# A change to a kernel

A Trainium2 kernel in raw Bass. Each change is traced through the code before it is run; then its result is given, and at the end why.

## The inputs

From the reference program:

~~~python
D_MODEL = 1024
BATCH = 1
SEQ = 512
DEPTH = 2
DEC_BATCH = 8
DEC_SEQ = 16
PAST_LEN = 1024
CHUNK = 64
N_META = 16
Q_BLOCK = 128
EPS = 1e-6
MLA_HEADS = 8
QK_NOPE = 64
QK_ROPE = 32
V_HEAD = 64
Q_LORA = 256
KV_LORA = 128
ROPE_THETA = 10000.0
HG_HEADS = 4
HG_DK = 128
HG_DV = 128
D_FF = 2816
CONV_W = 3
MLA_WIDTH = MLA_HEADS * V_HEAD
HG_KW = HG_HEADS * HG_DK
HG_WIDTH = HG_HEADS * HG_DV
MIX_WIDTH = MLA_WIDTH + HG_WIDTH
IN_WIDTH = Q_LORA + KV_LORA + QK_ROPE + 2 * HG_KW + 2 * HG_WIDTH
kernel_name = 'hymba_mla_hgrn2_convglu_stream_step'
_drawn_inputs = setup_inputs
def setup_inputs(seed: int = 0) -> dict:
    key = jax.random.key(seed)
    ks = jax.random.split(key, 26)
    f32 = jnp.float32
    def nrm(k, shape, scale=1.0):
        return jax.random.normal(k, shape, f32) * scale
    def gain(k, shape):
        return 1.0 + 0.05 * jax.random.normal(k, shape, f32)
    return {
        'x_prompt': nrm(ks[0], (BATCH, SEQ, D_MODEL)),
        'x_sample': nrm(ks[1], (DEC_BATCH, DEC_SEQ, D_MODEL)),
        'cache_kv_latent': nrm(ks[2], (DEPTH, DEC_BATCH, PAST_LEN, KV_LORA)),
        'cache_k_rope': nrm(ks[3], (DEPTH, DEC_BATCH, PAST_LEN, QK_ROPE)),
        'state_hgrn': nrm(ks[4], (DEPTH, DEC_BATCH, HG_HEADS, HG_DK, HG_DV), 0.5),
        'state_ffn_conv': nrm(ks[5], (DEPTH, DEC_BATCH, CONV_W - 1, D_FF)),
        'meta_tokens': nrm(ks[6], (N_META, D_MODEL)),
        'w_in': nrm(ks[7], (DEPTH, D_MODEL, IN_WIDTH), D_MODEL ** -0.5),
        'norm_mix_pre': gain(ks[8], (DEPTH, D_MODEL)),
        'norm_mix_post': gain(ks[9], (DEPTH, D_MODEL)),
        'q_norm': gain(ks[10], (DEPTH, Q_LORA)),
        'kv_norm': gain(ks[11], (DEPTH, KV_LORA)),
        'w_uq': nrm(ks[12], (DEPTH, Q_LORA, MLA_HEADS * (QK_NOPE + QK_ROPE)), Q_LORA ** -0.5),
        'w_uk': nrm(ks[13], (DEPTH, KV_LORA, MLA_HEADS, QK_NOPE), KV_LORA ** -0.5),
        'w_uv': nrm(ks[14], (DEPTH, KV_LORA, MLA_HEADS, V_HEAD), KV_LORA ** -0.5),
        'hg_lower_bounds': 1.0 + 0.1 * jax.random.normal(ks[15], (DEPTH, HG_KW), f32),
        'hg_out_norm': gain(ks[16], (DEPTH, HG_DV)),
        'w_out': nrm(ks[17], (DEPTH, MIX_WIDTH, D_MODEL), MIX_WIDTH ** -0.5),
        'norm_ffn_pre': gain(ks[18], (DEPTH, D_MODEL)),
        'norm_ffn_post': gain(ks[19], (DEPTH, D_MODEL)),
        'w_ffn_up': nrm(ks[20], (DEPTH, D_MODEL, 2 * D_FF), D_MODEL ** -0.5),
        'ffn_conv_w': nrm(ks[21], (DEPTH, CONV_W, D_FF), CONV_W ** -0.5),
        'ffn_conv_b': nrm(ks[22], (DEPTH, D_FF), 0.01),
        'w_ffn_down': nrm(ks[23], (DEPTH, D_FF, D_MODEL), D_FF ** -0.5),
        'final_norm': gain(ks[24], (D_MODEL,)),
    }
def setup_inputs(seed=0):
    import zlib
    import numpy as np
    out = dict(_drawn_inputs(seed))
    spreads = {}
    factors = {'q_norm': 4.356, 'ffn_conv_b': 6.862}
    for name, (base, spread) in spreads.items():
        noise = np.random.default_rng([zlib.crc32(name.encode()), seed]).standard_normal(out[name].shape)
        drawn = base * np.exp(spread * noise) if base else spread * noise
        out[name] = __import__('jax').numpy.asarray(drawn.astype(out[name].dtype))
    for name, factor in factors.items():
        out[name] = (out[name] * factor).astype(out[name].dtype)
    return out
~~~

## The kernel

This version passes the check below. Parts that the changes do not touch are left out, as marked.

~~~python
from contextlib import ExitStack
import numpy as np
import concourse.bass as bass
from concourse import mybir
F32 = mybir.dt.float32
F32R = mybir.dt.float32r
U8 = mybir.dt.uint8
BF16 = mybir.dt.bfloat16
ALU = mybir.AluOpType
ACT = mybir.ActivationFunctionType
AX_X = mybir.AxisListType.X
P = 128
D = 1024
KD = D // P
DEPTH = 2
META = 16
SEQ = 512
DB, DT = 8, 16
SAMP = DB * DT
PT = META + SEQ
T = PT + SAMP
# ... lines 22 to 25 left out
HM, NOPE, ROPE, VH = 8, 64, 32, 64
QL, KL = 256, 128
HG = 4
FF = 2816
KF = FF // P
FH = KF // 2
# ... lines 32 to 36 left out
W_PIECE = 1024
N_IN, N_UQ, N_OUT, N_UP, N_DOWN = 20, 2, KD, 2 * FH, FH
PIECES = N_IN + N_UQ + N_OUT + 2 * (N_UP + N_DOWN)
P_UQ = N_IN
P_OUT = P_UQ + N_UQ
P_UP = [P_OUT + N_OUT, P_OUT + N_OUT + N_UP + N_DOWN]
P_DOWN = [p + N_UP for p in P_UP]
RAW, SPL = 2, 3
T_HG = 4
# ... lines 46 to 54 left out
def build(nc, a):
# ... lines 56 to 59 left out
    with ctx:
        def S(name):
            if name not in sems:
                sems[name] = ctx.enter_context(nc.semaphore(name))
            return sems[name]
        X = sb(ctx, "X", [P, KD, T])
        Y = sb(ctx, "Y", [P, KD, T])
        Hh = sb(ctx, "Hh", [P, KD, T], F32R)
        Hl = sb(ctx, "Hl", [P, KD, T], F32R)
        wraw = sb(ctx, "wraw", [P, RAW, W_PIECE])
        whi = sb(ctx, "whi", [P, SPL, W_PIECE], F32R)
        wlo = sb(ctx, "wlo", [P, SPL, W_PIECE], F32R)
# ... lines 72 to 79 left out
        zero = sb(ctx, "zero", [P, 1])
# ... lines 81 to 83 left out
        acc = sb(ctx, "acc", [P, T])
        sq = sb(ctx, "sq", [P, 2, T])
        R = sb(ctx, "R", [P, T])
        R2 = sb(ctx, "R2", [P, T])
        tmp = sb(ctx, "tmp", [P, 2, T])
# ... lines 89 to 97 left out
        DE = sb(hg, "DE", [P, 2, T])
        Z = sb(hg, "Z", [P, 2, T])
# ... lines 100 to 111 left out
        vt = sb(pr, "vt", [P, 5, HM * VH])
# ... lines 113 to 125 left out
        def qpe(b):
            return (acc, R)[b // 4][64:96, P * (b % 4):P * (b % 4) + P]
# ... lines 128 to 131 left out
        gh = sb(ff, "gh", [P, FH, T], F32R)
        gl = sb(ff, "gl", [P, FH, T], F32R)
# ... lines 134 to 138 left out
        def pb(name):
            return ctx.enter_context(nc.psum_tensor(name, [P, 1024], F32))
# ... lines 141 to 146 left out
        def samples(ap, w=DT):
# ... lines 148 to 151 left out
        def squares(n):
            l, i = divmod(n, N_NORM)
# ... lines 154 to 157 left out
        for n in range(DEPTH * N_NORM + 1):
            for _ in range(NORM_SQ[n % N_NORM]):
# ... lines 160 to 169 left out
        def piece_end(g):
            l, p = divmod(g, PIECES)
            if p < N_IN:
                return "tile", l * TILES + p + 1
            if p < P_OUT:
                return "tile", l * TILES + T_UQ + 4 * (p - P_UQ) + 4
            if p < P_UP[0]:
                return "tile", l * TILES + T_OUT + p - P_OUT + 1
            for hf in range(2):
                if P_UP[hf] <= p < P_DOWN[hf]:
                    return "tile", l * TILES + T_UP[hf] + p - P_UP[hf] + 1
                if P_DOWN[hf] <= p < P_DOWN[hf] + N_DOWN:
                    i = p - P_DOWN[hf]
# ... lines 183 to 188 stand in the diff
            return R2[:, 0:PT] if u % 4 == 3 else Pp_[:, u % 4, :]
        def unit_keys(j):
            return META + P * (j + 1)
        def sub_halves(t, m):
            v = t[:, 0:T] if m <= 8 else t[:, META:PT]
            v = v.rearrange("p (b m) -> p b m", m=2 * m)
            nb = v.shape[1]
            return v[:, :, 0:m], v[:, :, m:2 * m], v[:, :, m - 1:m].broadcast_to([P, nb, m])
        def span(t, m):
            return t[:, 0:T] if m <= 8 else t[:, META:PT]
        def hq(h): return Y[:, 4 * (h % 2) + 0, :]
        def hk(h): return Y[:, 4 * (h % 2) + 1, :]
        def hG(h): return Y[:, 4 * (h % 2) + 2, :]
        def hv(h): return Y[:, 4 * (h % 2) + 3, :]
        N_CONST = 6
        def outer(n):
            l, i = divmod(n, N_NORM)
            return 4 * l + (0 if i == 0 else i - N_MIXPOST + 1)
        def inner(n):
            l, i = divmod(n, N_NORM)
# ... lines 209 to 211 left out
        def _(sp):
# ... lines 213 to 216 left out
            for g in range(DEPTH * PIECES):
                if g % PIECES == P_OUT + 5:
                    l = g // PIECES
# ... lines 220 to 225 left out
                if g >= RAW:
                    sp.wait_ge(S("w_split"), g - RAW + 1)
                sp.dma_start(wraw[:, g % RAW, :], a["wstream"][g // PIECES, g % PIECES])\
                    .then_inc(S(f"w_in{g % RAW}"), 16)
# ... lines 230 to 235 left out
                        sp.dma_start(t_[:, :] if len(t_.shape) == 2 else t_[:, :, :], a[name]).then_inc(S("const"), 16)
        @block.gpsimd
# ... lines 238 to 244 stand in the diff
                    pool.tensor_tensor(X[:, k, :], X[:, k, :], tmp[:, k % 2, :], ALU.add).then_inc(S("x"), 1)
            def decay_state(l, h):
                n = l * HG + h
                pool.wait_ge(S("dec"), n + 1)
                pool.wait_ge(S("o"), n + 1)
# ... lines 250 to 257 stand in the diff
                        pool.wait_ge(S("ob_split"), (l + 1) * HG)
                else:
                    pool.wait_ge(S("s0_decayed"), (l + 1) * HG - 1)
                for h in heads:
                    tt = l * TILES + T_UQ + h
                    pool.wait_ge(S(f"evac{tt % 2}"), slot_use(tt))
                    pool.tensor_tensor(Y[64:96, h, :], Y[64:96, h, :], tmp[64:96, h % 2, :], ALU.add)\
                        .then_inc(S("rotated"), 1)
                    pool.wait_ge(S("rotated"), l * HM + h + 1)
            def split_out(l, heads):
                pool.wait_ge(S("tile"), l * TILES + T_UQ)
                for h in heads:
                    n = l * HG + h
                    pool.wait_ge(S("ob"), n + 1)
                    pool.tensor_tensor(Hh[:, 4 + h, :], ob[:, h, :], zero[:, 0:1].broadcast_to([P, T]), ALU.add)\
                        .then_inc(S("ob_hi"), 1)
                    pool.wait_ge(S("ob_hi"), n + 1)
                    pool.tensor_tensor(Hl[:, 4 + h, :], ob[:, h, :], Hh[:, 4 + h, :], ALU.subtract).then_inc(S("ob_split"), 1)
            def normalize(l):
                for u in range(1, NU):
                    n = unit_keys(UNITS[u][1])
# ... lines 279 to 320 stand in the diff
                return pe.matmul(out, lhsT, rhs, start=start, stop=stop, skip_group_check=True)
            def tr(out, in_):
                n = in_.shape[0]
                return pe.transpose(out, in_, ident[0:n, 0:n])
            def norm_sum(n, ps):
# ... lines 326 to 328 left out
                for x in range(2):
                    m = mm(ps[:, 512 * x:512 * x + HALF], ones[:, :], acc[:, HALF * x:HALF * x + HALF])
                m.then_inc(S("ssum"), 1)
            def square_sum(n, k):
# ... lines 333 to 335 left out
                elif k == 0:
# ... lines 337 to 345 left out
            def tile(tt, chunks, rh, rl, ready=None, part=None, after=None):
                lo, hi = part or (0, len(chunks))
                if lo == 0:
                    tile_free(tt)
                for i in range(lo, hi):
                    g, c, k = chunks[i]
                    pe.wait_ge(S("w_split"), g + 1)
                    if ready is not None:
                        ready(k)
                    wh, wl = whi[:, g % SPL, c:c + P], wlo[:, g % SPL, c:c + P]
# ... lines 356 to 364 left out
                    if c + P == W_PIECE and len(chunks) == FH and not last:
                        m.then_inc(S("w_mid"), 1)
                    if after is not None:
                        after(k)
            def head_tile(l, h, i):
                g = l * PIECES + T_HG + 4 * h + i
                tile(l * TILES + T_HG + 4 * h + i, [(g, k * P, k) for k in range(KD)], Hh, Hl)
            def level(l, h, lv):
                n = (l * HG + h) * LV + lv
                m = LEVELS[lv]
                if m:
                    pe.wait_ge(S("Z"), (l * HG + h) * (LV - 1) + lv + 1)
# ... lines 377 to 497 left out
            def sample_turn(l, b):
# ... lines 499 to 509 left out
                tr(WB[0:DT, 0:P], Ps[:, b % 2, PAST:PAST + DT]).then_inc(S("s_turned"), 1)
# ... lines 511 to 520 left out
            for l in range(DEPTH):
# ... lines 522 to 572 left out
                for i in range(5):
                    cs = slice(META + P * i, META + P * i + P) if i < 4 else slice(0, META)
                    if i == 4:
                        pe.wait_ge(S("vt"), 5 * l + 1)
# ... lines 577 to 580 left out
                pe.wait_ge(S("q_nope"), HM * (l + 1))
# ... lines 582 to 585 left out
                pe.wait_ge(S("vt"), 5 * (l + 1))
# ... lines 587 to 593 left out
                pe.wait_ge(S("vt"), 5 * (l + 1))
# ... lines 595 to 598 left out
                pe.wait_ge(S("rotated"), HM * (l + 1))
                pe.wait_ge(S("qpe"), 2 * (l + 1))
# ... lines 601 to 631 left out
                for hf in range(2):
                    for i in range(2 * FH):
                        tile(t0 + T_UP[hf] + i, [(g0 + P_UP[hf] + i, k * P, k) for k in range(KD)], Hh, Hl,
                             (lambda k: pe.wait_ge(S("hl"), l * SPLITS + KD + 2 + k + 1)) if hf == i == 0 else None,
                             after=(lambda k: square_sum(n0 + N_FFNPRE, k)) if hf == i == 0 else None)
                    for n in range(KD):
                        tile(t0 + T_DOWN[hf] + n,
                             [(g0 + P_DOWN[hf] + (FH * n + k) // 8, (FH * n + k) % 8 * P, k) for k in range(FH)], gh, gl,
                             (lambda k: pe.wait_ge(S("gl"), l * KF + hf * FH + k + 1)) if n == 0 else None)
                norm_sum(n0 + N_FFNPOST, WA)
            for k in range(KD):
                square_sum(DEPTH * N_NORM, k)
        @block.scalar
        def _(act):
            count, last = {}, []
            def did(ins, name, at=None):
                count[name] = at or count.get(name, 0) + 1
                last[:] = [name]
                ins.then_inc(S(name), 1)
# ... lines 651 to 653 left out
            def f(*args, **kw):
                prev()
                return act.activation(*args, **kw)
# ... lines 657 to 669 left out
            def rstd(n, ps, width, dst):
# ... lines 671 to 674 left out
                used, before = ("R_used", outer(n)) if dst is R else ("R2_used", inner(n))
# ... lines 676 to 679 left out
            def split_x(l, n, c_w, ready):
                for k in range(KD):
                    ready(k)
                    did(f(Hh[:, k, :], X[:, k, :], ACT.Copy, scale=cols[:, l, c_w + k:c_w + k + 1]), "hh")
                    square_x(n, k, X[:, k, :])
            def hi_part(n, dst, src):
                act.wait_ge(S("hf"), n + 1)
                did(f(dst, src, ACT.Copy), "hh")
            def take(tt, dst, src=None, func=ACT.Copy, **kw):
                act.wait_ge(S("tile"), tt + 1)
# ... lines 690 to 699 stand in the diff
                else:
# ... lines 701 to 706 stand in the diff
                for i, src in enumerate((DE[:, 0, :], DE[:, 1, :], kvn[:, :])):
# ... lines 708 to 716 stand in the diff
                act.wait_ge(S("kpe"), l + 1)
                act.dma_start(a["o_kpe"][l], kpe[64:96, :]).then_inc(S("out"), 16)
                def gates(h):
                    n, th = l * HG + h, t0 + T_HG + 4 * h
# ... lines 721 to 727 left out
                    did(f(tmp[:, 0, :], hq(h), ACT.Sigmoid), "sig")
                    did(f(tmp[:, 1, :], gate[:, h % 2, :], ACT.Sigmoid), "sig")
                    exp_table()
                    did(f(hG(h), hG(h), ACT.Ln, scale=lbs[:, l, 1, h:h + 1], bias=lbs[:, l, 0, h:h + 1]), "gl_")
                def q_nope(h):
# ... lines 733 to 738 stand in the diff
                    for lv in range(LV - 1):
# ... lines 740 to 753 stand in the diff
                        did(f(tok[0:META, 640:768], ps[0:META, 640:768], ACT.Copy), "tok")
                    if h + 1 < HG:
# ... lines 756 to 760 left out
                    did(f(sq[:, c % 2, META:PT], WA[:, 0:512], ACT.Square), "act")
                    did(f(sq[:, c % 2, 0:META], WA[:, 512:512 + META], ACT.Square), "act")
                    did(f(sq[:, c % 2, PT:T], WA[:, 640:640 + SAMP], ACT.Square), "sq")
# ... lines 764 to 770 left out
                        act.wait_ge(S(f"sst_out{(h - 1) % 2}"), 16 * (2 * l + (h - 1) // 2 + 1))
                        act.dma_start(S0[:, (h - 1) % 2, :], a["s0"][l, h + 1]).then_inc(S(f"s0_in{(h - 1) % 2}"), 16)
# ... lines 773 to 778 stand in the diff
                act.dma_start(KT[96:100, :, :], a["krows"]).then_inc(S("maskrows"), 16)
                act.wait_ge(S("ob"), l * HG + HG)
# ... lines 781 to 784 left out
                for p in range(HM // 2):
                    tt = t0 + T_UK + p
                    act.wait_ge(S("tile"), tt + 1)
                    did(f(two(KT[0:64, 2 * p, :], PT // 2), halves(G[tt % 2], PT // 2, 0, 64), ACT.Copy), "act")
                    evac(tt, f(two(KT[0:64, 2 * p + 1, :], PT // 2), halves(G[tt % 2], PT // 2, 64, P), ACT.Copy))
                act.wait_ge(S("ql_ps"), 2 * l + 2)
                did(f(ntok, WB[0:DT, :], ACT.Copy), "ntok")
                for u in range(NU + 3):
# ... lines 793 to 807 left out
                    if u >= 3:
# ... lines 809 to 814 left out
                        did(f(Pt[0:w, v % 2, 0:rows], (WB, G[1])[v % 2][0:w, 0:rows], ACT.Copy), "Pt")
                for b in range(DB + 1):
                    if b < DB:
# ... lines 818 to 823 left out
                        did(f(Ps[:, sl, PAST:PAST + DT], WB[:, 512 + DT * sl:512 + DT * sl + DT], ACT.Exp,
                          bias=ms[:, sl, 3:4], accum_out=ms[:, sl, 5:6]), "s_exp")
                    if b >= 1:
                        v = b - 1
                        for x in range(2):
# ... lines 829 to 831 left out
                            did(f(Pts[:, 512 * x:512 * x + 512], G[1][:, 512 * x:512 * x + 512], ACT.Copy), "s_Pt")
                        act.wait_ge(S("s_turned"), 3 * (l * DB + v + 1))
                        act.wait_ge(S("s_Pt"), 3 * (l * DB + v) + 2)
                        did(f(Pts[0:DT, 8 * P:9 * P], WB[0:DT, 0:P], ACT.Copy), "s_Pt")
                act.wait_ge(S("out"), 32 * (l + 1))
                for n in range(KD):
                    tt = t0 + T_OUT + n
                    c = squares(n0 + N_MIXPOST) + n
# ... lines 840 to 845 stand in the diff
                rstd(n0 + N_FFNPRE, WA, D, R)
# ... lines 847 to 867 stand in the diff
                            square_x(n0 + N_FFNPOST, n, Y[:, n, :])
                exp_table()
                rstd(n0 + N_FFNPOST, WA, D, R)
                act.dma_start(a["o_conv"][l], cout[:, :, :]).then_inc(S("conv_out"), 16)
                act.wait_ge(S("conv_out"), 16 * (l + 1))
            for k in range(KD):
                act.wait_ge(S("x"), (2 * DEPTH - 1) * KD + k + 1)
                square_x(DEPTH * N_NORM, k, X[:, k, :])
            rstd(DEPTH * N_NORM, WA, D, R)
            for k in range(KD):
                act.wait_ge(S("y_out"), k + 1)
                act.dma_start(a["o_y"][k], Y[:, k, :]).then_inc(S("out"), 16)
            act.wait_ge(S("out"), 16 * (2 * DEPTH + KD))
        @block.vector
        def _(dve):
            count, last = {}, []
            def did(ins, name, at=None):
                count[name] = at or count.get(name, 0) + 1
                last[:] = [name]
                ins.then_inc(S(name), 1)
# ... lines 888 to 895 left out
            tt_, ts, stt, cp = (op(k) for k in (dve.tensor_tensor, dve.tensor_scalar, dve.scalar_tensor_tensor,
# ... lines 897 to 908 left out
            did(tt_(lbs[:, 0, 0, :], cols[:, 0, C_LB1:C_LB1 + HG], cols[:, 0, C_LB0:C_LB0 + HG], ALU.subtract), "lbd")
            def add_square(n, k, first):
                c = squares(n) + k
                dve.wait_ge(S("sq"), c + 1)
                if first:
                    if sums(n):
                        dve.wait_ge(S("ssum"), sums(n))
                    did(cp(acc[:, :], sq[:, c % 2, :]), "sq_added")
                else:
                    did(tt_(acc[:, :], acc[:, :], sq[:, c % 2, :], ALU.add), "sq_added")
            def col(l, c):
                return cols[:, l, c:c + 1]
            def split_cq(l):
                for k in range(2):
                    did(stt(tmp[:, k, :], DE[:, k, :], col(l, C_QN + k), R2[:, :], ALU.mult, ALU.mult), "hf")
                for k in range(2):
                    dve.wait_ge(S("hh"), l * SPLITS + KD + k + 1)
                    did(tt_(cql[:, k, :], tmp[:, k, :], cqh[:, k, :], ALU.subtract), "hl")
            def rest_of_x(l, base, c_w, k):
                dve.wait_ge(S("hh"), base + k + 1)
                did(stt(Hl[:, k, :], X[:, k, :], col(l, c_w + k), Hh[:, k, :], ALU.mult, ALU.subtract), "hl")
            def rotate(tt, dst, scale=1.0, slot=0):
                ps = G[tt % 2]
                step(stt(two(tmp[64:96, slot, :]), halves(ps, HALF, 96, P), scale, two(rope[96:P, :]), ALU.mult, ALU.mult))
                evac(tt, stt(two(dst), halves(ps, HALF, 64, 96), scale, two(rope[64:96, :]), ALU.mult, ALU.mult))
            def residual(l, n, c_w, r, then):
                dve.wait_ge(S("rstd"), n + 1)
                for k in range(KD + 2):
                    if k < KD:
                        if k >= 2:
                            dve.wait_ge(S("x"), r * KD + k - 1)
                        did(stt(tmp[:, k % 2, :], Y[:, k, :], col(l, c_w + k), R[:, :], ALU.mult, ALU.mult), "dx")
                    if k >= 2 and then:
                        then(k - 2)
                did(mark(), "R_used")
# ... lines 944 to 949 stand in the diff
                d1, d2, _ = sub_halves(d, m)
                step(tt_(d1, ref, g1, ALU.subtract))
                did(tt_(d2, g2, ref, ALU.subtract), "D")
            def hg_decayed(l, h, lv):
                n, m = l * HG + h, LEVELS[lv]
                dve.wait_ge(S("E"), n * (LV + 1) + lv + 1)
                e1, e2, _ = sub_halves(DE[:, lv % 2, :], m)
                z1, z2, _ = sub_halves(Z[:, lv % 2, :], m)
                k1, _, _ = sub_halves(hk(h), m)
                _, q2, _ = sub_halves(hq(h), m)
                step(tt_(z1, k1, e1, ALU.mult))
                did(tt_(z2, q2, e2, ALU.mult), "Z")
            def hg_take(l, h, lv):
                n, m, bank = (l * HG + h) * LV + lv, LEVELS[lv], 512 * (lv % 2)
                dve.wait_ge(S("A"), n + 1)
                mk = masks[:, lv, :]
# ... lines 966 to 969 left out
                did(keep(Am[:, 0:512].rearrange("p (j t) -> p j t", j=4),
                                    mk.rearrange("p (a t) -> p a t", a=1).broadcast_to([P, 4, P]),
                                    WA[:, bank:bank + 512].rearrange("p (j t) -> p j t", j=4)), "A_taken")
# ... lines 973 to 981 stand in the diff
                    dve.wait_ge(S("lb_sig"), 2)
                    step(fill(lbs[:, 0, 0, :], 0.0))
# ... lines 984 to 1008 stand in the diff
                    step(ts(hk(h), hk(h), lbs[:, l, 1, h:h + 1], None, ALU.mult))
                    did(tt_(hq(h), hq(h), tmp[:, 0, :], ALU.mult), "gated")
                    did(tt_(gate[:, h % 2, :], gate[:, h % 2, :], tmp[:, 1, :], ALU.mult), "gated")
                    dve.wait_ge(S("gl_"), n + 1)
                    step(scan(hG(h), reset[:, :], hG(h), 0.0, ALU.mult, ALU.add))
                def queries(h):
                    dve.wait_ge(S("q_nope"), l * HM + h + 1)
                    if h >= 2:
                        dve.wait_ge(S("rotated"), l * HM + h - 1)
                    rotate(t0 + T_UQ + h, Y[64:96, h, :], SCALE, h % 2)
                def new_state(h):
# ... lines 1020 to 1022 left out
                    did(tt_(S0[:, h % 2, :], S0[:, h % 2, :], WB[:, :], ALU.add), "s0_new")
                def finish(h):
                    dve.wait_ge(S("rstd"), n0 + N_HG + h + 1)
                    did(tt_(ob[:, h, :], ob[:, h, :], R2[:, :], ALU.mult), "ob")
                    did(mark(), "R2_used")
                gated(0)
                for h in range(HG):
                    n, th = l * HG + h, t0 + T_HG + 4 * (h + 1)
                    for i in range(LV + 2):
# ... lines 1032 to 1037 left out
                        if i == LV - 1:
                            G_, d = hG(h), DE[:, 0, :]
                            step(tt_(d[:, 0:META], G_[:, META - 1:META].broadcast_to([P, META]), G_[:, 0:META],
                                     ALU.subtract))
                            for lo, hi_, w in ((META, PT, P), (PT, T, DT)):
                                g3 = G_[:, lo:hi_].rearrange("p (b t) -> p b t", t=w)
                                e = tt_(d[:, lo:hi_].rearrange("p (b t) -> p b t", t=w),
                                        g3[:, :, w - 1:w].broadcast_to([P, (hi_ - lo) // w, w]), g3, ALU.subtract)
                                did(e, "dve" if lo == META else "D")
# ... lines 1047 to 1056 stand in the diff
                            hg_take(l, h, i - 2)
                    dve.wait_ge(S("E"), n * (LV + 1) + LV + 1)
                    did(tt_(hk(h), hk(h), DE[:, 0, :], ALU.mult), "kG")
                    did(tt_(hq(h), hq(h), DE[:, 1, :], ALU.mult), "qG")
                    dve.wait_ge(S("tok"), 2 * n + 1)
                    did(tt_(Z[:, :, :].rearrange("p a n -> p (a n)")[:, 0:DB * P].rearrange("p (b v) -> p b v", b=DB),
                            vtok[:, 512:640].rearrange("p (a v) -> p a v", a=1).broadcast_to([P, DB, P]),
                            ind[:, :].rearrange("p (b a) -> p b a", a=1).broadcast_to([P, DB, P]), ALU.mult), "v_apart")
# ... lines 1065 to 1070 left out
                    for j in range(4):
                        dve.wait_ge(S("state"), 5 * n + j + 1)
                        e_ = META + P * (j + 1) - 1
                        did(stt(st[:, j + 1, :], st[:, j, :], DE[:, 1, e_:e_ + 1], WA[:, P * j:P * j + P], ALU.mult, ALU.add), "state")
# ... lines 1075 to 1080 left out
                    for (p0, p1), (a0, a1) in (((0, 512), (META, PT)), ((512, 512 + META), (0, META))):
                        step(stt(ob[:, h, a0:a1], WA[:, p0:p1], col(l, C_HGN), gt[:, a0:a1], ALU.mult, ALU.mult))
                    step(stt(ob[:, h, PT:T], WA[:, 640:640 + SAMP], col(l, C_HGN), gt[:, PT:T], ALU.mult, ALU.mult))
                    if n:
                        dve.wait_ge(S("s0_decayed"), n)
                    did(cp(dec[:, :].rearrange("p (b a) -> p b a", a=1), samples(DE[:, 1, PT:T])[:, :, DT - 1:DT]), "dec")
                    dve.wait_ge(S("ssum"), sums(n0 + N_HG + h))
                    did(mark(), "o_taken")
                    did(cp(acc[:, :], sq[:, c % 2, :]), "sq_added")
                new_state(HG - 1)
                queries(HG)
                queries(HG + 1)
# ... lines 1093 to 1098 stand in the diff
                step(cp(KT[64:96, :, :], kpe[64:96, 0:PT].rearrange("p (a n) -> p a n", a=1).broadcast_to([32, HM, PT])))
                for i in range(5):
# ... lines 1101 to 1104 left out
                    did(cp(vt[0:np_, i, :], ps[0:np_, c:c + 512]), "vt")
                dve.wait_ge(S("ql_ps"), 2 * l + 1)
                dve.wait_ge(S("rotated"), HM * (l + 1))
                did(cp(ql.rearrange("p (b h t) -> p h b t", h=HM, t=DT),
                       G[1][:, :].rearrange("p (h b t) -> p h b t", h=HM, t=DT)), "ql")
                for u in range(NU + 4):
                    if u < NU:
# ... lines 1112 to 1114 left out
                        if j < 0:
                            s3 = ps[0:META, 0:P].rearrange("p (h k) -> p h k", h=HM)
                            p3 = Pp(0)[0:META, 0:P].rearrange("p (h k) -> p h k", h=HM)
                            step(rmax(mxm[:, 0, :], s3, AX_X))
                            did(tt_(p3, s3, mxm[:, 0, :].rearrange("p (h a) -> p h a", a=1)
                                    .broadcast_to([META, HM, META]), ALU.subtract), "max")
                        else:
                            did(rmax(mx[:, u % 4, 0:1], ps[:, 0:unit_keys(j)], AX_X, negate=True), "max")
                    if 1 <= u < NU + 1:
                        v = u - 1
                        dve.wait_ge(S("exp"), l * NU + v + 1)
                        if v == 0:
                            step(rsum(mxm[:, 1, :], p3, AX_X))
                            step(recip(mxm[:, 2, :], mxm[:, 1, :]))
                            did(tt_(p3, p3, mxm[:, 2, :].rearrange("p (h a) -> p h a", a=1)
                                    .broadcast_to([META, HM, META]), ALU.mult), "probs_meta")
                        else:
                            did(recip(mx[:, v % 4, 2:3], mx[:, v % 4, 1:2]), "inv_sum")
                    if u >= 4:
# ... lines 1134 to 1137 left out
                        if j < 0:
                            for par in range(2):
# ... lines 1140 to 1142 left out
                                did(tt_(Hl[rows, 0:4, 0:META], o4, Hh[rows, 0:4, 0:META], ALU.subtract),
                                    "oa_taken" if par else "dve")
                        else:
                            rows, q0 = slice(64 * (h % 2), 64 * (h % 2) + 64), META + P * j
                            step(cp(Hh[rows, h // 2, q0:q0 + P], o))
                            did(tt_(Hl[rows, h // 2, q0:q0 + P], o, Hh[rows, h // 2, q0:q0 + P], ALU.subtract), "oa_taken")
                for b in range(DB + 2):
                    sl = b % 2
                    if b < DB:
                        m = ms[:, sl, :]
                        dve.wait_ge(S("s_scores"), l * (DB - 1) + max(b, 1))
                        step(rmax(m[:, 1:2], WB[:, 512 + DT * sl:512 + DT * sl + DT], AX_X, negate=True))
                        step(rmax(m[:, 0:1], (G[0], WA)[sl][:, :], AX_X, negate=True))
                        did(tt_(m[:, 3:4], m[:, 0:1], m[:, 1:2], ALU.min), "s_max")
                    if b >= 2:
                        v = b - 2
                        dve.wait_ge(S("s_oa"), l * DB + v + 1)
                        did(cp(OL[:, :, DT * v:DT * v + DT], WB[:, P:2 * P].rearrange("p (h t) -> p h t", h=HM)), "ol_taken")
                    if b < DB:
                        dve.wait_ge(S("s_exp"), l * DB + b + 1)
                        step(tt_(m[:, 6:7], m[:, 4:5], m[:, 5:6], ALU.add))
# ... lines 1164 to 1166 left out
                for par in range(2):
                    rows = slice(64 * par, 64 * par + 64)
                    o = WA[0:VH, :].rearrange("p (g a t) -> p a g t", g=4, a=2)[:, par, :, :]
                    step(cp(Hh[rows, 0:4, PT:T], o))
                    e = tt_(Hl[rows, 0:4, PT:T], o, Hh[rows, 0:4, PT:T], ALU.subtract)
                    if par == 0:
                        step(e)
# ... lines 1174 to 1179 stand in the diff
                dve.wait_ge(S("rstd"), n0 + N_FFNPRE + 1)
                step(fill(ax[:, :, 0:2], 0.0))
                dve.wait_ge(S("cst_in"), 16 * (l + 1))
                for hf in range(2):
# ... lines 1184 to 1189 stand in the diff
                            sv = samples(s_[:, 2 + PT:EXT], DT + 2)
                            step(cp(sv[:, :, 0:2], cst[:, 16 * fc:16 * fc + 16].rearrange("p (b t) -> p b t", t=2)))
                            dve.wait_ge(S("tile"), tt + 1)
                            ps = G[tt % 2]
                            step(tt_(s_[:, 2:2 + HALF], ps[:, 0:HALF], R[:, 0:HALF], ALU.mult))
                            step(tt_(s_[:, 2 + HALF:2 + PT], ps[:, 512:512 + PT - HALF], R[:, HALF:PT], ALU.mult))
                            evac(tt, tt_(sv[:, :, 2:], samples(ps[:, 512 + PT - HALF:512 + HALF]), samples(R[:, PT:T]),
                                         ALU.mult))
                            step(cp(cout[:, fc, 0:2], s_[:, PT:PT + 2]))
                            step(cp(cout[:, fc, 2:18].rearrange("p (b t) -> p b t", t=2), sv[:, :, DT:DT + 2]))
                            if ff_:
                                dve.wait_ge(S("silu"), ff_)
                            n_ = EXT - 2
# ... lines 1203 to 1212 stand in the diff
                            dve.wait_ge(S("tile"), tt + 1)
                            d = two(tmp[:, ff_ % 2, :])
                            step(tt_(d, halves(G[tt % 2]), d, ALU.mult))
                            did(mark(), "gv")
# ... lines 1217 to 1225 stand in the diff
                            evac(tt, mark())
                            add_square(n0 + N_FFNPOST, n, n == 0)
                if l + 1 < DEPTH:
                    residual(l, n0 + N_FFNPOST, C_FFNPOST, 2 * l + 1,
                             lambda k: rest_of_x(l + 1, (l + 1) * SPLITS, C_MIXPRE, k))
                else:
                    residual(l, n0 + N_FFNPOST, C_FFNPOST, 2 * l + 1,
                             None)
            dve.wait_ge(S("rstd"), DEPTH * N_NORM + 1)
            for k in range(KD):
                did(stt(Y[:, k, :], X[:, k, :], col(0, C_FIN + k), R[:, :], ALU.mult, ALU.mult), "y_out")
def layouts(x):
# ... lines 1238 to 1253 left out
    uq_cols = np.concatenate([h * (NOPE + ROPE) + np.concatenate(
        [np.arange(NOPE), NOPE + np.arange(ROPE), NOPE + ROPE // 2 + np.arange(ROPE // 2), NOPE + np.arange(ROPE // 2)])
        for h in range(HM)])
    stream = []
    for l in range(DEPTH):
# ... lines 1259 to 1261 left out
        parts = [blocks(x["w_in"][l][:, in_cols]),
                 uq.reshape(2, 4, P, 256).transpose(0, 2, 1, 3).reshape(2, P, W_PIECE),
                 blocks(x["w_out"][l])]
        for hf in range(2):
            parts.append(blocks(av[:, hf * 2 * FH * P:(hf + 1) * 2 * FH * P]))
            dn = x["w_ffn_down"][l][hf * FH * P:(hf + 1) * FH * P].reshape(FH, P, KD, P)
            parts.append(dn.transpose(2, 0, 1, 3).reshape(FH, 8, P, P).transpose(0, 2, 1, 3).reshape(FH, P, W_PIECE))
        stream.append(np.concatenate(parts, 0))
    ins["wstream"] = np.stack(stream)
    ins["wA"] = np.concatenate([x["w_uk"].reshape(DEPTH, KL, 512), x["w_uv"].reshape(DEPTH, KL, 512)], 2)
    ins["wB"] = x["w_uk"].transpose(0, 3, 2, 1).reshape(DEPTH, NOPE, 1024)
    ins["ckT"] = x["cache_kv_latent"].transpose(0, 1, 3, 2)
    ins["cpe"] = x["cache_k_rope"].transpose(0, 1, 3, 2)
    ins["ctok"] = x["cache_kv_latent"].reshape(DEPTH, DB, PC, P, KL).transpose(0, 1, 3, 2, 4).reshape(DEPTH, DB, P, PAST)
    ins["s0"] = x["state_hgrn"].transpose(0, 2, 3, 1, 4).reshape(DEPTH, HG, P, DB * P)
    ins["cst"] = x["state_ffn_conv"].transpose(0, 3, 1, 2).reshape(DEPTH, KF, P, DB * 2).transpose(0, 2, 1, 3)\
        .reshape(DEPTH, P, KF * DB * 2)
# ... lines 1279 to 1336 left out
~~~

## The check

Each version is built for the chip and then run in the instruction-level simulator with its race detector on. The run must end, and the outputs must be finite and agree with the reference within bounds. A version can fail by a data race, a semaphore race, a deadlock, NaN or inf, wrong values, a read of memory that it has not written, or a refusal by the build. The simulator fills memory that was never written with NaN and refuses most reads of bytes that still belong to an earlier tile.

## Change 1, to the kernel above

~~~diff
--- before.py
+++ after.py
@@ -183,6 +183,10 @@
                     if i == N_DOWN - 1:
                         return "tile", l * TILES + T_DOWN[hf] + KD
                     return "w_mid", (2 * l + hf) * (N_DOWN - 1) + i + 1
+        def down_ends():
+            ends = [((8 * i + 7, 0), (0, i)) for i in range(N_DOWN - 1)]
+            ends += [((FH * n + FH - 1, 1), (n, None)) for n in range(KD)]
+            return [e for _, e in sorted(ends)]
         UNITS = [(0, -1)] + [(h, j) for h in range(HM) for j in range(4)]
         NU = len(UNITS)
         def Pp(u):
@@ -238,7 +242,6 @@
         def _(pool):
             pool.memset(zero[:, :], 0.0).then_inc(S("zero"), 1)
             pool.wait_ge(S("zero"), 1)
-            zb = zero[:, 0:1].broadcast_to([P, W_PIECE])
             def residual(r):
                 for k in range(KD):
                     pool.wait_ge(S("dx"), r * KD + k + 1)
@@ -250,8 +253,7 @@
                 s3 = S0[:, h % 2, :].rearrange("p (b v) -> p b v", b=DB)
                 pool.tensor_tensor(s3, s3, dec[:, :].rearrange("p (b a) -> p b a", a=1).broadcast_to([P, DB, P]),
                                    ALU.mult).then_inc(S("s0_decayed"), 1)
-            def add_rotated(l, heads, g):
-                pool.wait_ge(S("w_split"), g)
+            def add_rotated(l, heads):
                 if heads[0]:
                     pool.wait_ge(S("s0_decayed"), (l + 1) * HG)
                     if heads[0] > HG:
@@ -279,42 +281,26 @@
                     pool.wait_ge(S("inv_sum"), l * (NU - 1) + u)
                     pp = Pp(u)[:, 0:n]
                     pool.tensor_tensor(pp, pp, mx[:, u % 4, 2:3].broadcast_to([P, n]), ALU.mult).then_inc(S("probs"), 1)
-            for g in range(DEPTH * PIECES):
-                l, i = divmod(g, PIECES)
+            for l in range(DEPTH):
                 for h in range(HG):
-                    if i == (T_HG + 11, T_HG + 15, P_UQ + 1, P_OUT + 2)[h]:
-                        decay_state(l, h)
-                if i == P_OUT:
-                    add_rotated(l, range(HG), g)
-                if i == P_OUT + 1:
-                    split_out(l, range(HG - 1))
-                if i == P_OUT + 2:
-                    add_rotated(l, (HG, HG + 1), g)
-                    split_out(l, [HG - 1])
-                    add_rotated(l, (HG + 2, HG + 3), g)
-                if i == P_OUT + 3:
-                    pool.wait_ge(S("vt"), 5 * l + 1)
-                    pool.wait_ge(S("w_split"), g)
-                    for x in range(2):
-                        if l or x:
-                            pool.wait_ge(S("qpe"), 2 * l + x)
-                        pool.tensor_copy((acc, R)[x][64:96, 0:512].rearrange("p (b h t) -> p h b t", h=HM, t=DT),
-                                               Y[64:96, :, PT + 64 * x:PT + 64 * x + 64].rearrange("p h (b t) -> p h b t", t=DT))\
-                            .then_inc(S("qpe"), 1)
-                    pool.wait_ge(S("qpe"), 2 * l + 2)
-                    normalize(l)
-                if i == P_UP[0] + 2:
-                    residual(2 * l)
-                if l and i == 2:
-                    residual(2 * l - 1)
-                pool.wait_ge(S(f"w_in{g % RAW}"), 16 * (g // RAW + 1))
-                if g >= SPL:
-                    pool.wait_ge(S(piece_end(g - SPL)[0]), piece_end(g - SPL)[1])
-                raw, hi, lo = wraw[:, g % RAW, :], whi[:, g % SPL, :], wlo[:, g % SPL, :]
-                pool.tensor_tensor(hi, raw, zb, ALU.add).then_inc(S("w_hi"), 1)
-                pool.wait_ge(S("w_hi"), g + 1)
-                pool.tensor_tensor(lo, raw, hi, ALU.subtract).then_inc(S("w_split"), 1)
-            residual(2 * DEPTH - 1)
+                    decay_state(l, h)
+                    if h == HG - 2:
+                        add_rotated(l, range(HG))
+                        split_out(l, range(HG - 1))
+                add_rotated(l, (HG, HG + 1))
+                split_out(l, [HG - 1])
+                add_rotated(l, (HG + 2, HG + 3))
+                pool.wait_ge(S("vt"), 5 * l + 1)
+                for x in range(2):
+                    if l or x:
+                        pool.wait_ge(S("qpe"), 2 * l + x)
+                    pool.tensor_copy((acc, R)[x][64:96, 0:512].rearrange("p (b h t) -> p h b t", h=HM, t=DT),
+                                           Y[64:96, :, PT + 64 * x:PT + 64 * x + 64].rearrange("p h (b t) -> p h b t", t=DT))\
+                        .then_inc(S("qpe"), 1)
+                pool.wait_ge(S("qpe"), 2 * l + 2)
+                normalize(l)
+                residual(2 * l)
+                residual(2 * l + 1)
         @block.tensor
         def _(pe):
             def mm(out, lhsT, rhs, start=True, stop=True):
@@ -690,10 +676,20 @@
                 return f(dst, halves(G[tt % 2]) if src is None else src, func, **kw)
             def evac(tt, ins):
                 did(ins, f"evac{tt % 2}", slot_use(tt))
+            def w_high(l, p):
+                g = l * PIECES + p
+                if g >= DEPTH * PIECES:
+                    return
+                act.wait_ge(S(f"w_in{g % RAW}"), 16 * (g // RAW + 1))
+                if g >= SPL:
+                    act.wait_ge(S(piece_end(g - SPL)[0]), piece_end(g - SPL)[1])
+                did(f(whi[:, g % SPL, :], wraw[:, g % RAW, :], ACT.Copy), "w_hi")
             for l in range(DEPTH):
                 t0, n0 = l * TILES, l * N_NORM
                 if l == 0:
+                    w_high(0, 0)
                     split_x(l, n0 + N_MIXPRE, C_MIXPRE, lambda k: act.wait_ge(S(f"x_in{k}"), 16))
+                    w_high(0, 1)
                     act.wait_ge(S("lbd"), 1)
                     did(f(lbs[:, 1, 0, :], lbs[:, 0, 0, :], ACT.Sigmoid), "lb_sig")
                     did(f(lbs[:, 1, 1, :], lbs[:, 0, 0, :], ACT.Sigmoid, scale=-1.0), "lb_sig")
@@ -701,6 +697,7 @@
                     split_x(l, n0 + N_MIXPRE, C_MIXPRE, lambda k: act.wait_ge(S("x"), (2 * l - 1) * KD + k + 1))
                 exp_table()
                 rstd(n0 + N_MIXPRE, WA, D, R)
+                w_high(l, 2)
                 act.dma_start(wA[:, :], a["wA"][l]).then_inc(S("wA_in"), 16)
                 for i in range(2):
                     act.dma_start(S0[:, i, :], a["s0"][l, i]).then_inc(S(f"s0_in{i}"), 16)
@@ -708,9 +705,14 @@
                     n, k = (n0 + N_CQ, i) if i < 2 else (n0 + N_CKV, 0)
                     act.wait_ge(S(f"evac{(t0 + i) % 2}"), slot_use(t0 + i))
                     square_x(n, k, src)
+                    w_high(l, SPL + i)
+                w_high(l, SPL + 3)
                 rstd(n0 + N_CQ, WA, QL, R2)
+                w_high(l, SPL + T_HG)
                 for k in range(2):
                     hi_part(2 * l + k, cqh[:, k, :], tmp[:, k, :])
+                w_high(l, SPL + T_HG + 1)
+                w_high(l, SPL + T_HG + 2)
                 rstd(n0 + N_CKV, WA, KL, R2)
                 act.wait_ge(S("kvn"), l + 1)
                 act.dma_start(a["o_kv"][l], kvn[:, :]).then_inc(S("out"), 16)
@@ -733,6 +735,7 @@
                     tt = t0 + T_UQ + h
                     act.wait_ge(S("tile"), tt + 1)
                     did(f(two(Y[0:64, h, :]), halves(G[tt % 2], p1=64), ACT.Copy, scale=SCALE), "q_nope")
+                w_high(l, SPL + T_HG + 3)
                 gates(0)
                 for h in range(HG):
                     n = l * HG + h
@@ -740,14 +743,19 @@
                         act.wait_ge(S("D"), n * LV + lv + 1)
                         d = span(DE[:, lv % 2, :], LEVELS[lv])
                         did(f(d, d, ACT.Exp), "E")
+                        if lv in (0, 2, 4) and h + 1 < HG:
+                            w_high(l, SPL + T_HG + 4 * (h + 1) + lv // 2)
                         if h == HG - 1 and lv in (0, 2, 4):
                             q_nope(lv // 2)
                             if lv == 4:
                                 q_nope(3)
+                                w_high(l, SPL + P_UQ)
                     act.wait_ge(S("Z"), n * (LV - 1) + LV - 2)
                     did(f(DE[:, 1, :], hG(h), ACT.Exp), "E")
                     act.wait_ge(S("D"), n * LV + LV)
                     did(f(DE[:, 0, :], DE[:, 0, :], ACT.Exp), "E")
+                    if h + 1 < HG:
+                        w_high(l, SPL + T_HG + 4 * (h + 1) + 3)
                     for ps, tok, name in ((WA, vtok, "v_turned"), (WB, ktok, "k_turned")):
                         act.wait_ge(S(name), n + 1)
                         did(f(tok[:, 0:640], ps[:, 0:640], ACT.Copy), "act")
@@ -773,6 +781,7 @@
                 act.dma_start(Y[96:100, :, :], a["qrows"]).then_inc(S("maskrows"), 16)
                 for h in range(HG + 2, HM):
                     q_nope(h)
+                w_high(l, SPL + P_UQ + 1)
                 act.wait_ge(S("sst_out0"), 16 * 2 * (l + 1))
                 act.wait_ge(S("sst_out1"), 16 * 2 * (l + 1))
                 act.wait_ge(S("pst_out"), 16 * HG * (l + 1))
@@ -840,6 +849,8 @@
                     act.wait_ge(S(sq_free(c)[0]), sq_free(c)[1])
                     did(take(tt, two(sq[:, c % 2, :]), func=ACT.Square), "sq")
                     evac(tt, f(two(Y[:, n, :]), halves(G[tt % 2]), ACT.Copy))
+                    if n + 1 < KD:
+                        w_high(l, SPL + P_OUT + n)
                 rstd(n0 + N_MIXPOST, WA, D, R)
                 split_x(l, n0 + N_FFNPRE, C_FFNPRE, lambda k: act.wait_ge(S("x"), 2 * l * KD + k + 1))
                 act.dma_start(cst[:, :], a["cst"][l]).then_inc(S("cst_in"), 16)
@@ -847,21 +858,25 @@
                 for hf in range(2):
                     for i in range(FH + 1):
                         ff_ = l * KF + hf * FH + i
+                        w_high(l, P_UP[hf] + 2 * i + 2)
                         if i >= 1:
                             act.wait_ge(S("gv"), ff_)
                             if hf and i == 1:
                                 act.wait_ge(S("tile"), t0 + T_DOWN[0] + KD)
                             did(f(gh[:, i - 1, :], tmp[:, (ff_ - 1) % 2, :], ACT.Copy), "gh")
                         if i < FH:
+                            w_high(l, P_UP[hf] + 2 * i + 3)
                             act.wait_ge(S("conv"), ff_ + 1)
                             if ff_ >= 2:
                                 act.wait_ge(S("gl"), ff_ - 1)
                             d = tmp[:, ff_ % 2, :]
                             did(f(d[:, 0:PT], cc[:, 0:PT], ACT.Silu), "act")
                             did(f(samples(d[:, PT:T]), samples(cc[:, 2 + PT:EXT], DT + 2)[:, :, 0:DT], ACT.Silu), "silu")
-                    for n in range(KD):
+                    for n, i in down_ends():
                         tt = t0 + T_DOWN[hf] + n
-                        if hf == 0:
+                        if i is not None:
+                            w_high(l, P_DOWN[hf] + i + SPL)
+                        elif hf == 0:
                             evac(tt, take(tt, two(Y[:, n, :])))
                         else:
                             act.wait_ge(S("y2"), l * KD + n + 1)
@@ -944,6 +959,11 @@
             def scaled(tt, dst):
                 dve.wait_ge(S("tile"), tt + 1)
                 evac(tt, tt_(two(dst), halves(G[tt % 2]), two(R[:, :]), ALU.mult))
+            def w_low(l, p):
+                g = l * PIECES + p
+                if g < DEPTH * PIECES:
+                    dve.wait_ge(S("w_hi"), g + 1)
+                    did(tt_(wlo[:, g % SPL, :], wraw[:, g % RAW, :], whi[:, g % SPL, :], ALU.subtract), "w_split")
             def hg_diff(l, h, lv):
                 n, m, G_, d = l * HG + h, LEVELS[lv], hG(h), DE[:, lv % 2, :]
                 g1, g2, ref = sub_halves(G_, m)
@@ -973,9 +993,10 @@
             for l in range(DEPTH):
                 t0, n0 = l * TILES, l * N_NORM
                 if l == 0:
+                    w_low(0, 0)
                     for k in range(KD):
                         rest_of_x(l, 0, C_MIXPRE, k)
-                if l == 0:
+                    w_low(0, 1)
                     dve.wait_ge(S("const"), 16 * N_CONST)
                     step(cp(reset[:, :], reset_f))
                     step(cp(masks[:, :, :].rearrange("p (a b) t -> p a (b t)", a=2), mask_f))
@@ -984,25 +1005,34 @@
                     step(fill(lbs[:, 0, 1, :], 1.0))
                 step(fill(Am[:, :], 0.0))
                 dve.wait_ge(S("rstd"), n0 + N_MIXPRE + 1)
+                w_low(l, 2)
                 for i, dst in enumerate((DE[:, 0, :], DE[:, 1, :], kvn[:, :])):
                     scaled(t0 + i, dst)
+                    if i < 2:
+                        w_low(l, SPL + i)
                 add_square(n0 + N_CQ, 0, True)
                 add_square(n0 + N_CQ, 1, False)
+                w_low(l, SPL + 2)
                 dve.wait_ge(S("tile"), t0 + 4)
                 rotate(t0 + 3, kpe[64:96, :])
+                w_low(l, SPL + 3)
                 step(tt_(kpe[64:96, :], kpe[64:96, :], tmp[64:96, 0, :], ALU.add))
                 did(tt_(kpe[64:96, :], kpe[64:96, :], R[64:96, :], ALU.mult), "kpe")
                 scaled(t0 + T_HG, hv(0))
                 dve.wait_ge(S("rstd"), n0 + N_CQ + 1)
+                w_low(l, SPL + T_HG)
                 split_cq(l)
                 did(mark(), "R2_used")
                 add_square(n0 + N_CKV, 0, True)
                 scaled(t0 + T_HG + 1, hk(0))
+                w_low(l, SPL + T_HG + 1)
                 scaled(t0 + T_HG + 2, hq(0))
+                w_low(l, SPL + T_HG + 2)
                 dve.wait_ge(S("rstd"), n0 + N_CKV + 1)
                 did(stt(kvn[:, :], kvn[:, :], col(l, C_KVN), R2[:, :], ALU.mult, ALU.mult), "kvn")
                 did(mark(), "R2_used")
                 scaled(t0 + T_HG + 3, gate[:, 0, :])
+                w_low(l, SPL + T_HG + 3)
                 def gated(h):
                     n = l * HG + h
                     dve.wait_ge(S("sig"), 3 * (n + 1))
@@ -1047,10 +1077,12 @@
                         if i in (1, 3, 5, 8) and h + 1 < HG:
                             x = (1, 3, 5, 8).index(i)
                             scaled(th + x, (hv(h + 1), hk(h + 1), hq(h + 1), gate[:, (h + 1) % 2, :])[x])
+                            w_low(l, SPL + T_HG + 4 * (h + 1) + x)
                         elif i in (1, 3, 5):
                             queries(i // 2)
                             if i == 5:
                                 queries(3)
+                                w_low(l, SPL + P_UQ)
                         if i == 3 and h:
                             finish(h - 1)
                         if i >= 2:
@@ -1093,6 +1125,7 @@
                 finish(HG - 1)
                 for h in range(HG + 2, HM):
                     queries(h)
+                w_low(l, SPL + P_UQ + 1)
                 dve.wait_ge(S("sst_out0"), 16 * 2 * (l + 1))
                 dve.wait_ge(S("sst_out1"), 16 * 2 * (l + 1))
                 dve.wait_ge(S("pst_out"), 16 * HG * (l + 1))
@@ -1174,6 +1207,8 @@
                 did(e, "oas_taken")
                 for n in range(KD):
                     add_square(n0 + N_MIXPOST, n, n == 0)
+                    if n + 1 < KD:
+                        w_low(l, SPL + P_OUT + n)
                 dve.wait_ge(S(f"evac{(t0 + T_OUT + KD - 1) % 2}"), slot_use(t0 + T_OUT + KD - 1))
                 residual(l, n0 + N_MIXPOST, C_MIXPOST, 2 * l,
                          lambda k: rest_of_x(l, l * SPLITS + KD + 2, C_FFNPRE, k))
@@ -1184,6 +1219,10 @@
                     for i in range(FH + 1):
                         ff_ = l * KF + hf * FH + i
                         fc = hf * FH + i
+                        w_low(l, P_UP[hf] + 2 * i + 2)
+                        if i >= 1:
+                            dve.wait_ge(S("gh"), ff_)
+                            did(tt_(gl[:, i - 1, :], tmp[:, (ff_ - 1) % 2, :], gh[:, i - 1, :], ALU.subtract), "gl")
                         if i < FH:
                             tt = t0 + T_UP[hf] + 2 * i
                             s_ = ax[:, ff_ % 2, :]
@@ -1203,10 +1242,8 @@
                             step(ts(cc[:, 0:n_], s_[:, 0:n_], col(l, C_CW + fc), col(l, C_CB + fc), ALU.mult, ALU.add))
                             step(stt(cc[:, 0:n_], s_[:, 1:1 + n_], col(l, C_CW + KF + fc), cc[:, 0:n_], ALU.mult, ALU.add))
                             did(stt(cc[:, 0:n_], s_[:, 2:2 + n_], col(l, C_CW + 2 * KF + fc), cc[:, 0:n_], ALU.mult, ALU.add), "conv")
-                        if i >= 1:
-                            dve.wait_ge(S("gh"), ff_)
-                            did(tt_(gl[:, i - 1, :], tmp[:, (ff_ - 1) % 2, :], gh[:, i - 1, :], ALU.subtract), "gl")
                         if i < FH:
+                            w_low(l, P_UP[hf] + 2 * i + 3)
                             tt = t0 + T_UP[hf] + 2 * i + 1
                             dve.wait_ge(S("silu"), ff_ + 1)
                             step(tt_(tmp[:, ff_ % 2, :], tmp[:, ff_ % 2, :], R[:, :], ALU.mult))
@@ -1217,9 +1254,11 @@
                             evac(tt, mark())
                     if hf:
                         did(mark(), "R_used")
-                    for n in range(KD):
+                    for n, i in down_ends():
                         tt = t0 + T_DOWN[hf] + n
-                        if hf:
+                        if i is not None:
+                            w_low(l, P_DOWN[hf] + i + SPL)
+                        elif hf:
                             dve.wait_ge(S("tile"), tt + 1)
                             step(tt_(two(Y[:, n, :]), two(Y[:, n, :]), halves(G[tt % 2]), ALU.add))
                             did(mark(), "y2")
~~~

### Trace

1. The hunks in order.
 - `down_ends()`: a merged list of piece ends and tile ends.
 - Pool: `zb`, the `w_split` waits and the split loop go; what remains runs as one body per layer.
 - ACT: `w_high` writes `whi[g % 3]` from `wraw[g % 2]` and increments `w_hi`. Calls sit in the prologue, the head loop, after the queries, in T_OUT, and in the up and down loops.
 - DVE: `w_low` writes `wlo` and increments `w_split`, at matching places. The `gl` subtract moves ahead of the convolution.

2. Are pieces split in order, so that `did`'s count equals g+1? Constants: P_UQ=20, P_OUT=22, P_UP=[30,63], P_DOWN=[52,85], PIECES=96.
 - ACT, layer 0: 0, 1, 2; then 3, 4, 5; 6; 7; 8, 9; 10. Head 0 gives 11 to 14, head 1 gives 15 to 18, head 2 gives 19 to 22. Head 3 gives 23, then 24. T_OUT n=0..6 gives 25 to 31.
 - Up half 0: i=0 gives 32 and 33, i=10 gives 52 and 53, i=11 gives 54. Down gives 55 to 64. Up half 1 gives 65 to 87, down 88 to 97. Pieces 96 and 97 are layer 1's 0 and 1, which explains the `l == 0` guard.
 - Layer 1 stops at 191 through `g < DEPTH * PIECES`.
 - DVE: 0, 1, 2, 3, 4, 5, 6, 7, 8, 9, 10, then the same from 11 on. The counts agree.

3. Who orders the buffers? `w_high` waits for `w_in` and for `piece_end(g - SPL)`. `w_low` waits for `w_hi >= g+1`, so the PE's reads of `wlo[g % 3]` are behind it transitively. The SP reloads `wraw` only after `w_split >= g-RAW+1`, which follows both reads. DVE's read of `whi` for piece g-3 precedes its `w_split`, hence the PE's tile, hence the rewrite. No unordered pair. `w_hi` is incremented by ACT alone and `w_split` by DVE alone.

4. Operands: an ACT Copy from fp32 SBUF to F32R SBUF is the form already used for `Hh`; a DVE subtract to F32R is the form used for `Hl`. Both DVE inputs start at partition 0, so the Trainium skill's hazard of two SBUF inputs in different quadrants does not arise. Its warning that a same-engine dependent pair needs a semaphore concerns pairs touching the same bytes. `w_low`'s producer `whi` is on ACT and is waited for, and `f` shows `prev()` before each activation.

5. Now the blocking question: ACT and DVE run strictly in order, so can a wait for a PE tile sit ahead of work that the tile needs?
 - Start: `w_high(0)` precedes `split_x`, and `w_low(0)` precedes `rest_of_x`, so tile 0 and its `square_sum` can run while ACT squares. Tile 2 needs tile 0's `evac`, which needs R, so the norm sum was already ahead of tile 2. Pieces 0 and 1 suffice.
 - Piece 3 waits for tile 0, piece 4 for tile 1, piece 5 for tile 2. ACT's third square needs the slot of the first; DVE's two `add_square` calls stand before `w_low(l, SPL + 2)`. No cycle.
 - Before `rstd` of CQ, DVE has evacuated tiles 0 to 4, so the PE can reach at most tile 6 there; pieces up to 6 are split. Before CKV, tiles up to 6 are evacuated, the PE reaches at most 8, and pieces up to 9 are split.

6. Head loop, h=0. After E(0), `w_high(11)` waits for tile 8. DVE takes tile 8 at i=1, before its i=2 work. The hidden lines place `hg_decayed`; the printed `hg_take(l, h, i - 2)` suggests level i-1, so only E(0) is required by then. Pieces 12 and 13 repeat this at lv 2 and 4 against i=3 and 5. Piece 14 waits for tile 11 after the last E. DVE takes tile 11 at i=8, ahead of its last `hg_take` calls, so the PE cannot have put the turns into WA before it. Closed, save for the hidden order inside i.

7. Head 3: `w_high(23)` waits for T_UQ tile 3. That tile needs tile T_UQ+1's `evac`, done by `queries(1)` at i=3; `q_nope(3)` waits for the same tile anyway. `queries(2)` waits for Pool's `rotated`; Pool reaches it after `decay_state` of heads 0, 1 and 2, all fed before head 3.

8. Pool's order. Old triggers were pieces 15, 19, 21, then add at 22, split at 23, then decay 3, add, split, add at 24. The new sequence is identical. Did a removed `w_split` wait guard anything else? `add_rotated` still waits for `s0_decayed` and `evac`, and each add waits for `rotated`. The copy into `acc` and `R` waits for `vt >= 5*l+1`, which follows `finish(HG - 1)`, hence the last `rstd` and the PE's read of `acc`. `residual(2*l+1)` moves ahead of the next layer's `decay_state`, in step with its `dx`. Nothing is lost.

9. T_OUT: at n, piece 25+n waits for tile T_OUT+n, already taken. Tiles n+1 and n+2 own split pieces. The SP block at piece 27 has left-out lines; it is reached after piece 26's load, needing `w_split >= 25`, met by piece 24 before attention, as formerly.

10. Up loop, i: piece P_UP+2i+2 waits for tile 2i-1, whose slot was evacuated in DVE's trip i-2. Then `gv`, `gh`. Piece 2i+3 waits for tile 2i, split in trip i-1. ACT waits for `conv` only afterwards, and DVE's `w_low` of 2i+3 follows `conv` but precedes `silu`, which ACT supplies after `w_high`. The moved `gl` waits for `gh(ff_)`, which ACT issues before waiting for `conv`: no cycle. With half 1, `gh` at i=1 already waits for the last down tile, which covers `gl`'s overwrite. At i=11, piece 54 waits for tile 21.

11. Down loop: ends are 7, 10, 15, 21, 23, 31, 32, ..., 79, 87; chunk 87 appears once because i stops at 9. `w_mid` gives ten increments per half. Entry (23) lies in tile 2, needing tile 0's evacuation at 10, earlier in both lists. In half 1, `y2`, square and `add_square` follow the same order on both engines. No cycle.

12. Weighing: no race, value or legality fault was found. The riskiest new access is ACT's blocking `w_high(l, SPL + T_HG + 4 * (h + 1) + lv // 2)`, closed by DVE taking that same tile at i=1, 3, 5 after needing only E(lv). Remaining doubt lies in left-out PE and SP lines. The forecast is a pass.

Verdict before the run: it passes the check (chance of passing: 83 in 100).

### Result

The version passed the check. It also gave the right result on a Trainium2 chip.

## Why change 1 passed

A near version deadlocked:

~~~text
DeadlockException: Deadlock detected!
simulate(): machine quiescent with 5 timeline(s) still parked — deadlock:
  Core 0: DVE waits for ACT, ACT waits for DVE.
  Core 0: DVE is stuck at I-17817 (EventSemaphore, just before kernel.py:909): w_hi (Sem183) is 5 and must be >= 6. ACT I-14623 (Activation, kernel.py:642) would add 1, but comes 3 instructions after I-14618, where ACT is stuck; 186 more instructions would add to it.
  Core 0: ACT is stuck at I-14618 (EventSemaphore, just before kernel.py:642): sq_added (Sem134) is 0 and must be >= 1. DVE I-17821 (TensorCopy, kernel.py:909) would add 1, but comes 3 instructions after I-17817, where DVE is stuck; 45 more instructions would add to it.
[cut]
~~~

From that version to this one:

~~~diff
--- before.py
+++ after.py
@@ -1009,7 +1009,9 @@
                 for i, dst in enumerate((DE[:, 0, :], DE[:, 1, :], kvn[:, :])):
                     scaled(t0 + i, dst)
-                    w_low(l, SPL + i)
+                    if i < 2:
+                        w_low(l, SPL + i)
                 add_square(n0 + N_CQ, 0, True)
                 add_square(n0 + N_CQ, 1, False)
+                w_low(l, SPL + 2)
                 dve.wait_ge(S("tile"), t0 + 4)
                 rotate(t0 + 3, kpe[64:96, :])
~~~

The riskiest place is the layer-0 prologue, where ACT and DVE each hand the other work in order. On ACT, the third trip of the `for i, src in enumerate(...)` loop squares `kvn` into the two-slot `sq` before `w_high(l, SPL + i)` writes piece 5. That square reuses the slot of the first `DE` square, so ACT needs `sq_added` to reach 1. `square_x` is left out, but the message prints this wait.

On DVE, `add_square(n0 + N_CQ, 0, True)` gives that count. The passing version runs both `add_square` calls before `w_low(l, SPL + 2)`, and `if i < 2:` limits the loop to pieces 3 and 4.

The near version called `w_low(l, SPL + i)` at i=2 too. DVE then waited for `w_hi` of piece 5: "w_hi (Sem183) is 5 and must be >= 6". ACT stood at "sq_added (Sem134) is 0 and must be >= 1". The needed TensorCopy I-17821 came after I-17817, where DVE was stuck, and ACT's I-14623 came after I-14618. Each producer stood behind its own engine's wait.

The message shows the cycle. The rule comes from the code's order and from the Trainium skill's PSUM page, which calls the ScalarE and VectorE queues strict FIFO. The passing version also gave the right result on the chip.

The trace in hindsight. Step 5 decided it: "ACT's third square needs the slot of the first; DVE's two `add_square` calls stand before `w_low(l, SPL + 2)`" is exactly the pair in the near version's message. Step 12 ranked a head-loop call as riskiest, while the only printed failure is the prologue pair.

One step has false words. Step 8 says `residual(2*l+1)` "moves ahead of the next layer's `decay_state`". It was already ahead: the old code ran `residual(2 * l - 1)` at piece 2 and the first `decay_state` at piece 15.

The piece, tile and chunk counts in steps 2 and 5 to 11 recount correctly. Steps 6 and 9 rested partly on left-out lines, and so did step 12. The pass settles those doubts for this run.

To carry over. When blocking work is moved into two in-order engine streams that already feed each other, check at each inserted wait that its producer does not stand behind a wait for something this engine issues later, starting with two-slot buffers such as `sq`.
